# A change to a kernel

A Trainium2 kernel in raw Bass for eight cores. Each change is traced through the code before it is run; then its result is given, and at the end why.

## The inputs

From the reference program:

~~~python
D_MODEL = 1024
BATCH = 8
SEQ = 4096
DEPTH = 1
CHUNK = 64
Q_BLOCK = 128
LRU_WIDTH = 512
LRU_BLOCKS = 8
LRU_BLOCK_DIM = LRU_WIDTH // LRU_BLOCKS
CONV_WIDTH = 4
LRU_C = 8.0
MLA_HEADS = 8
QK_NOPE_DIM = 64
QK_ROPE_DIM = 32
V_HEAD_DIM = 64
Q_LORA_RANK = 384
KV_LORA_RANK = 256
ROPE_THETA = 10000.0
MLA_WIDTH = MLA_HEADS * V_HEAD_DIM
D_MIX = LRU_WIDTH + MLA_WIDTH
IN_COLS = 2 * LRU_WIDTH + Q_LORA_RANK + KV_LORA_RANK + QK_ROPE_DIM
D_FF = 2816
EPS = 1e-6
def setup_inputs(seed: int = 0) -> dict:
    key = jax.random.key(seed)
    ks = iter(jax.random.split(key, 40))
    f32 = jnp.float32
    def nrm(shape, fan_in):
        return jax.random.normal(next(ks), shape, f32) * (fan_in ** -0.5)
    def gain(shape):
        return 1.0 + 0.01 * jax.random.normal(next(ks), shape, f32)
    def bias(shape):
        return 0.01 * jax.random.normal(next(ks), shape, f32)
    L = DEPTH
    x = jax.random.normal(next(ks), (BATCH, SEQ, D_MODEL), f32)
    offset = jax.random.randint(next(ks), (BATCH, 1), 0, 65536, dtype=jnp.int32)
    positions = (offset + jnp.arange(SEQ, dtype=jnp.int32)[None, :]).astype(jnp.int32)
    a0 = jax.random.uniform(next(ks), (L, LRU_WIDTH), f32, 0.9, 0.999)
    sa = a0 ** (1.0 / LRU_C)
    lru_lambda = jnp.log(sa) - jnp.log1p(-sa)
    return {
        "x": x,
        "positions": positions,
        "g_ffn1_pre": gain((L, D_MODEL)),
        "g_ffn1_post": gain((L, D_MODEL)),
        "w_ffn1_gate": nrm((L, D_MODEL, D_FF), D_MODEL),
        "w_ffn1_up": nrm((L, D_MODEL, D_FF), D_MODEL),
        "w_ffn1_down": nrm((L, D_FF, D_MODEL), D_FF),
        "g_mix_pre": gain((L, D_MODEL)),
        "g_mix_post": gain((L, D_MODEL)),
        "w_in": nrm((L, D_MODEL, IN_COLS), D_MODEL),
        "conv_w": nrm((L, CONV_WIDTH, LRU_WIDTH), CONV_WIDTH),
        "conv_b": bias((L, LRU_WIDTH)),
        "w_lru_a": nrm((L, LRU_BLOCKS, LRU_BLOCK_DIM, LRU_BLOCK_DIM), LRU_BLOCK_DIM),
        "b_lru_a": bias((L, LRU_WIDTH)),
        "w_lru_x": nrm((L, LRU_BLOCKS, LRU_BLOCK_DIM, LRU_BLOCK_DIM), LRU_BLOCK_DIM),
        "b_lru_x": bias((L, LRU_WIDTH)),
        "lru_lambda": lru_lambda,
        "q_a_norm": gain((L, Q_LORA_RANK)),
        "w_q_b": nrm((L, Q_LORA_RANK, MLA_HEADS * (QK_NOPE_DIM + QK_ROPE_DIM)), Q_LORA_RANK),
        "kv_a_norm": gain((L, KV_LORA_RANK)),
        "w_kv_b": nrm((L, KV_LORA_RANK, MLA_HEADS * (QK_NOPE_DIM + V_HEAD_DIM)), KV_LORA_RANK),
        "w_out": nrm((L, D_MIX, D_MODEL), D_MIX),
        "g_ffn2_pre": gain((L, D_MODEL)),
        "g_ffn2_post": gain((L, D_MODEL)),
        "w_ffn2_gate": nrm((L, D_MODEL, D_FF), D_MODEL),
        "w_ffn2_up": nrm((L, D_MODEL, D_FF), D_MODEL),
        "w_ffn2_down": nrm((L, D_FF, D_MODEL), D_FF),
    }
~~~

## The kernel

This version passes the check below. Parts that the changes do not touch are left out, as marked.

~~~python
import math
from contextlib import ExitStack
import numpy as np
import concourse.bass as bass
import concourse.mybir as mybir
from concourse.bass_utils import run_bass_kernel_spmd
F32 = mybir.dt.float32
BF16 = mybir.dt.bfloat16
I32 = mybir.dt.int32
AF = mybir.ActivationFunctionType
ALU = mybir.AluOpType
D = 1024
S = 4096
T = 512
NT = S // T
DFF = 2816
EPS = 1e-6
NV = 88
# ... lines 19 to 28 left out
    return c1, float(np.float32(c2)), c3
C1, C2, C3 = _split_2pi()
# ... lines 31 to 37 stand in the diff
def norm_order():
    out = [(("pre", 0), 8)]
    for n in range(NT):
        if n > 0:
            out.append((("prem", n - 1), 8))
        if n < NT - 1:
            out.append((("pre", n + 1), 8))
# ... lines 45 to 54 left out
NORM = {}
# ... lines 56 to 58 left out
    NORM[_m] = len(NORM)
# ... lines 60 to 96 left out
def pre_units(i, v):
    out = []
    if v == 2:
        out.append(("ss", "post", i))
    if v == 14:
        out.append(("ss", "prem", i))
    if 18 <= v < 24:
        out.append(("p", i, v - 18))
    if v == 23:
        out.append(("ss", "q", i))
    if v == 25:
# ... lines 108 to 121 stand in the diff
    if 0 <= n - 2 < NT and SLOTS + s < TAIL:
        out.append((n - 2, SLOTS + s))
    if 0 <= n - 1 < NT and s < TAIL:
        out.append((n - 1, s))
    return out
def unit_order():
    out = [(("ss", "pre", 0), (3, 4, 5, 6))]
    def put(banks, *keys):
        out.extend((key, banks) for key in keys)
    def put_attention(banks, a, t):
        nkc = 4 * (a + 1)
        if t < 8 * nkc:
# ... lines 134 to 140 stand in the diff
            for i, v in active(n, s):
                put((3, 4, 5, 6), *pre_units(i, v))
            if s == 20 and n < NT - 1:
                put((3, 4, 5, 6), ("ss", "pre", n + 1))
    for v in range(TAIL):
# ... lines 146 to 152 stand in the diff
            put((3, 4, 5, 6), ("ss", "postm", 0))
        if v == 42:
            put((3, 4, 5, 6), ("ss", "pre", NT))
    for n in range(NT, NF):
        for s in range(SLOTS):
            a, t0, t1 = ATT.get((n, s), (0, 0, 0))
            banks = (0, 1, 2) if t1 > t0 else (0, 1, 2, 3, 4, 5)
# ... lines 160 to 165 stand in the diff
                if 8 <= s < 12:
                    put(banks, ("w", n - 7, 2 * (s - 8)), ("w", n - 7, 2 * (s - 8) + 1))
                if s == 13:
                    put(banks, ("ss", "postm", n - 7))
                if s == 22:
                    put(banks, ("ss", "pre", n + 1))
    out.append((("ss", "post", NF - 1), (0, 1, 2)))
# ... lines 173 to 201 left out
def build():
# ... lines 203 to 209 left out
    vecs = dram_in("vecs", [128, NV])
# ... lines 211 to 233 left out
    YLd = dram("YLd", [NT, 4, 128, T], BF16)
    x3, h13, h23, out3 = [t.rearrange("(c p) t -> p c t", p=128) for t in (xT, h1, h2, outT)]
    with ExitStack() as es:
# ... lines 237 to 240 left out
        def sems(name, n):
            return [sem("%s%d" % (name, k)) for k in range(n)]
        ROW = 104448
        AR = sb("AR", [128, ROW], BF16)
        VEC = sb("VEC", [128, NV], F32)
        ONES = sb("ONES", [128, 128], BF16)
# ... lines 247 to 249 left out
        HALO = sb("HALO", [128, 12], F32)
# ... lines 251 to 255 left out
        def b16(o, n):
            return AR[:, o:o + n]
# ... lines 258 to 268 left out
        RS = f32(29696, T)
# ... lines 270 to 273 left out
        HI = chunks32(40448, 8)
# ... lines 275 to 284 left out
        CVB = [b16(o + 2560, T) for o in LRU0]
# ... lines 286 to 292 left out
        WKV = b16(88576, 2048)
# ... lines 294 to 297 left out
        QTS = chunks16(97792, 4)
        VS = [b16(99840, 640), b16(100480, 640)]
# ... lines 300 to 307 stand in the diff
        def pt(a, k):
            return b16((ATT1 if a else ATT0) + 4096 + T * (k % 4), T)
        def rec(a):
            return f32((ATT1 if a else ATT0) + 2048, T)[96:128, :]
        def ym(a, c):
            return b16((ATT1 if a else ATT0) + 6144 + T * c, T)
        def yl(a, c):
# ... lines 315 to 321 stand in the diff
        d_vec, d_bd, d_pw, d_tbl = sem("d_vec"), sem("d_bd"), sem("d_pw"), sem("d_tbl")
        d_w0 = sems("d_wa", 8)
        d_wb = sems("d_wb", 8)
        d_w = sems("d_w", 4)
        d_cv = sems("d_cv", 4)
        d_hi = sems("d_hi", 8)
        d_xr7 = sems("d_xr7", 8)
        d_xr = sems("d_xr", 3)
        d_o = sems("d_o", 8)
        d_pos = sems("d_pos", 2)
        d_tb = sems("d_tb", 2)
        d_qts = sems("d_qts", 4)
        d_kts = sems("d_kts", 2)
# ... lines 335 to 340 stand in the diff
        s_sq = sem("s_sq")
        s_add = sem("s_add")
        s_ss = sem("s_ss")
        s_rs = sem("s_rs")
# ... lines 345 to 354 left out
        s_const, s_lt, s_vc = sem("s_const"), sem("s_lt"), sem("s_vc")
# ... lines 356 to 360 left out
        s_qm = sem("s_qm")
# ... lines 362 to 365 left out
        s_yl = sem("s_yl")
        s_y = sem("s_y")
# ... lines 368 to 373 left out
        s_vo = sem("s_vo")
# ... lines 375 to 386 left out
        s_wg = sem("s_wg")
# ... lines 388 to 435 left out
        with nc.Block() as block:
            @block.sync
            def _(e):
                loaded = 0
                def load_input(n, c):
# ... lines 441 to 444 left out
                    e.dma_start(out=HI[c], in_=x3[:, c, n * T:n * T + T]).then_inc(d_hi[c], 16)
                def load_input_again(i, c):
                    e.wait_ge(s_xn, 8 * (i + 1) + c + 1)
                    e.dma_start(out=HI[c], in_=x3[:, c, i * T:i * T + T]).then_inc(d_hi[c], 16)
# ... lines 449 to 453 left out
                def load_residual(kind, i, c):
# ... lines 455 to 459 left out
                    elif k == 0:
                        e.wait_ge(s_ss, NORM[("kv", NT - 1)] + 1)
# ... lines 462 to 517 left out
                def load_table(i):
# ... lines 519 to 521 left out
                    else:
                        e.wait_ge(s_qm, 8 * i)
                    e.dma_start(out=TBL[64:128, :], in_=ropeT[:, i * T:i * T + T]).then_inc(d_tbl, 16)
                def first_part(i, v):
                    if 5 <= v < 13:
# ... lines 527 to 535 stand in the diff
                    store_block(k)
# ... lines 537 to 570 left out
                        store("postm", 0, 2 * (v - 37) + 1)
# ... lines 572 to 577 stand in the diff
                                load_residual("post", n - 1, 1)
# ... lines 579 to 600 left out
            def _(e):
# ... lines 602 to 611 left out
                def first_part(i, v):
                    if v == 26:
                        e.wait_ge(s_kr, i + 1)
                        if i > 0:
                            e.wait_ge(d_krs, 16 * i)
                        ta, tb = QM[0]
                        e.tensor_tensor(out=KRS[64:96, :], in0=ta[64:96, :], in1=tb[64:96, :], op=ALU.add).then_inc(s_kra, 1)
                        e.wait_ge(s_kra, i + 1)
                        e.dma_start(out=KRd[i, :, :], in_=KRS[64:96, :]).then_inc(d_krs, 16)
                    if 28 <= v < 32:
                        for h in (2 * (v - 28), 2 * (v - 28) + 1):
                            ta, tb = QM[h % 2]
                            e.wait_ge(s_qm, 8 * i + h + 1)
                            if 2 * i + h // 4 > 0:
                                e.wait_ge(d_qts[h % 4], 16 * (2 * i + h // 4))
                            e.tensor_tensor(out=QTS[h % 4][64:96, :], in0=ta[64:96, :], in1=tb[64:96, :], op=ALU.add).then_inc(s_qr, 1)
# ... lines 628 to 646 stand in the diff
                    e.wait_ge(d_vs[0], 16 * 2 * (a + 1))
                    e.wait_ge(d_vs[1], 16 * 2 * (a + 1))
                    e.dma_start(out=KT[a][0:64, :, :], in_=KTd[a, :, :, :].rearrange("h p t -> p h t")).then_inc(d_kv[a % 2], 16)
                    e.dma_start(out=KT[a][64:96, :, :], in_=KRd[a, :, :].unsqueeze(1).broadcast_to([32, 8, T])).then_inc(d_kv[a % 2], 16)
                    e.dma_start(out=VV[a], in_=Vd[a, :, :, :].rearrange("s p x -> p s x")).then_inc(d_kv[a % 2], 16)
                def load_queries(a, h):
                    for b in range(4):
                        e.wait_ge(d_qts[b], 16 * 2 * (a + 1))
# ... lines 655 to 663 stand in the diff
                        if k < 30:
# ... lines 665 to 682 left out
                for v in range(TAIL):
                    for i, w in active(NT, v):
                        first_part(i, w)
                    if v == 0:
                        e.wait_ge(s_h, 8 * (NT - 1))
                        load_keys(0)
                        e.wait_ge(s_dn, 16 * NT)
# ... lines 690 to 701 stand in the diff
                    e.wait_ge(s_s, pairs_before(a) + 16 * (a + 1))
# ... lines 703 to 709 left out
            def _(e):
# ... lines 711 to 732 left out
                def score(a, t):
                    h, kc = t // (4 * (a + 1)), t % (4 * (a + 1))
# ... lines 735 to 745 left out
                def value(a, t):
                    nkc = 4 * (a + 1)
                    h, kc = t // nkc, t % nkc
# ... lines 749 to 752 left out
                    e.matmul(ps[0:96, qlo:T], lhsT=values_and_ones(kc, h), rhs=pt(a, t)[:, qlo:T], start=kc == 0, stop=kc == nkc - 1).then_inc(s_pv, 1)
# ... lines 754 to 758 left out
                def main(n, s):
                    a, t0, t1 = ATT.get((n, s), (0, 0, 0))
                    t = t0
                    if s < 22:
                        Wv = wait_block(("gu", n, s))
                        for half in (0, 1):
                            ps = take(("gu"[half], n, s))
                            for kc in range(8):
                                if s == 0 and half == 0:
                                    e.wait_ge(s_xn, 8 * n + kc + 1)
# ... lines 769 to 790 left out
                def project(Wv, o, key, done):
                    ps = take(key)
# ... lines 793 to 800 stand in the diff
                        elif kind == "p":
                            if c == 0:
                                e.wait_ge(s_xm, 8 * i + 8)
                            project(WLAT, 1024 * c, key, s_win)
                        elif kind == "wx":
                            project(WLRU, 2048 * c, key, s_wx)
                        elif kind == "wg":
                            project(WLRU, 2048 * c + 1024, key, s_wg)
                        elif kind == "br":
                            ps = take(key)
                            e.wait_ge(s_cvb, 4 * i + c + 1)
                            e.matmul(ps, lhsT=BD[:, c * 128:c * 128 + 128], rhs=CVB[c % 2], start=True, stop=True)
                        elif kind == "bi":
                            ps = take(key)
                            e.matmul(ps, lhsT=BD[:, 512 + c * 128:640 + c * 128], rhs=CVB[c % 2], start=True, stop=True).then_inc(s_bd, 1)
                        elif kind == "qp":
                            ps = take(key)
                            e.wait_ge(s_qn, 3 * i + 3)
                            for kc in range(3):
                                o = (c * 3 + kc) * 128
                                ins = e.matmul(ps, lhsT=WQ[:, o:o + 128], rhs=QN[kc], start=kc == 0, stop=kc == 2)
                            ins.then_inc(s_qp, 1)
                        elif kind == "kp":
                            ps = take(key)
                            e.wait_ge(s_kvn, 2 * i + 2)
                            for kc in range(2):
                                o = (kc * 4 + c) * 128
                                ins = e.matmul(ps, lhsT=WKV[:, o:o + 128], rhs=KVN[kc], start=kc == 0, stop=kc == 1)
                            ins.then_inc(s_kp, 1)
                        else:
                            ps = take(key)
                            for kc in range(2):
                                ins = e.matmul(ps, lhsT=KVN[kc][:, c * 128:c * 128 + 128], rhs=WKV[:, 1024 + kc * 512:1536 + kc * 512], start=kc == 0, stop=kc == 1)
                            ins.then_inc(s_vp, 1)
                def project_out(a, c):
                    if c % 2 == 0:
                        out_w[0] = wait_block(("wo", a, c // 2))
# ... lines 838 to 845 stand in the diff
                out_w = [None]
                e.wait_ge(s_const, 1)
                sum_up("pre", 0)
                for n in range(NT):
                    for s in range(SLOTS):
                        main(n, s)
                        if n == 1 and s == 18:
# ... lines 853 to 864 stand in the diff
                        project_out(0, v - 24)
                    if v == 34:
                        sum_up("postm", 0)
                    if v == 42:
                        sum_up("pre", NT)
# ... lines 870 to 875 stand in the diff
                            if 8 <= s < 12:
# ... lines 877 to 880 left out
                            if s == 22:
                                sum_up("pre", n + 1)
                sum_up("post", NF - 1)
            @block.scalar
            def _(e):
                ac = Chain()
                def square(m, c, src):
                    if c == 0 and norm_before(m) is not None:
                        e.wait_ge(s_ss, NORM[norm_before(m)] + 1)
                    e.activation(out=squares(m)[c], in_=src, func=AF.Square).then_inc(s_sq, 1)
                def rstd(m, n, dst):
                    k = NORM[m]
                    ps = bank(("ss", m[0], m[1]))
                    e.wait_ge(s_ss, k + 1)
                    e.activation(out=dst, in_=ps, func=AF.Ln, scale=1.0 / n, bias=EPS).then_inc(s_ac, ac.tick())
                    e.wait_ge(s_ac, ac.n)
                    e.activation(out=dst, in_=dst, func=AF.Exp, scale=-0.5).then_inc(s_rs, 1)
                def sines(b):
# ... lines 899 to 902 left out
                    e.activation(out=X, in_=X, func=AF.Sin, scale=VEC[:, 86:87]).then_inc(s_sin, 1)
# ... lines 904 to 929 left out
                def prob(a, t):
                    kc = t % (4 * (a + 1))
# ... lines 932 to 941 left out
                def first_part(i, v):
# ... lines 943 to 972 left out
                    if v == 26:
                        if i > 0:
                            e.wait_ge(s_kvn, 2 * i)
                        rstd(("kv", i), 256, RSKV)
                    if 27 <= v < 31:
                        for h in (2 * (v - 27), 2 * (v - 27) + 1):
                            e.wait_ge(s_qp, 8 * i + h + 1)
# ... lines 980 to 999 stand in the diff
                    if k == 1:
                        e.wait_ge(s_wx, q + 1)
                        e.wait_ge(s_halo, q + 1)
                        e.activation(out=XL[b][:, 3:3 + T], in_=bank(("wx", i, c)), func=AF.Copy).then_inc(s_xl, 1)
                        e.wait_ge(s_wg, q + 1)
                        if q >= 2:
                            e.wait_ge(s_yl, q - 1)
# ... lines 1007 to 1038 stand in the diff
                            J = 22 * n + s
                            e.wait_ge(s_g, J + 1)
# ... lines 1041 to 1047 left out
                        if n < NT - 1:
                            if 15 <= s < 19:
                                for c in (2 * (s - 15), 2 * (s - 15) + 1):
                                    e.wait_ge(d_hi[c], 16 * (input_load(n + 1) + 1))
# ... lines 1052 to 1082 left out
                for n in range(NT, NF):
                    for s in range(SLOTS):
                        a, t0, t1 = ATT.get((n, s), (0, 0, 0))
                        if s < 22:
# ... lines 1087 to 1089 left out
                            half = t0 + 8 * (t1 - t0) // 16
                            probs(a, t0, half)
# ... lines 1092 to 1101 stand in the diff
                                mixer_out(n - 7, 2 * (s - 8) + 1)
                            if s == 15:
# ... lines 1104 to 1121 left out
                rstd(("post", NF - 1), 1024, RS)
            @block.vector
# ... lines 1124 to 1136 stand in the diff
                    e.tensor_scalar(out=GP[:, 16:24], in0=VEC[:, 40:48], scalar1=0.5, scalar2=None, op0=ALU.mult)
                    e.tensor_scalar(out=CL[:, 8:12], in0=VEC[:, 73:77], scalar1=0.5, scalar2=None, op0=ALU.mult)
                    e.tensor_scalar(out=CL[:, 12:16], in0=VEC[:, 77:81], scalar1=0.5, scalar2=None, op0=ALU.mult)
                    Y_, E_, Z_, Z2_, P_, Q_ = (LT[:, 4 * k:4 * k + 4] for k in range(6))
                    e.tensor_scalar(out=Y_, in0=VEC[:, 81:85], scalar1=-1.0, scalar2=None, op0=ALU.mult).then_inc(s_vc, vc.tick())
                    e.wait_ge(s_vc, vc.n)
                    e.tensor_tensor(out=Q_, in0=Y_, in1=VEC[:, 81:85], op=ALU.max).then_inc(s_lt, 1)
                    e.wait_ge(s_ex, 1)
                    e.tensor_scalar(out=Q_, in0=E_, scalar1=2.0, scalar2=None, op0=ALU.add).then_inc(s_vc, vc.tick())
# ... lines 1146 to 1152 left out
                    for kk in (11, 9, 7, 5, 3, 1):
# ... lines 1154 to 1156 left out
                        e.tensor_scalar(out=P_, in0=P_, scalar1=1.0 / kk, scalar2=None, op0=ALU.add).then_inc(s_vc, vc.tick())
# ... lines 1158 to 1161 left out
                    e.scalar_tensor_tensor(out=P_, in0=P_, scalar=2.0, in1=Q_, op0=ALU.mult, op1=ALU.add).then_inc(s_vc, vc.tick())
# ... lines 1163 to 1166 left out
                def add(m, j):
                    A, B = squares(m)[2 * j], squares(m)[2 * j + 1]
                    e.wait_ge(s_sq, SQ0[m] + 2 * j + 2)
                    e.tensor_tensor(out=A, in0=A, in1=B, op=ALU.add).then_inc(s_add, 1)
                def normed(n, c0, c1):
                    H = HI if n < NT else HF
                    e.wait_ge(s_rs, NORM[("pre", n)] + 1)
                    if n > 0:
                        e.wait_ge(s_u, 22 * n)
                    for c in range(c0, c1):
                        g = (0 if n < NT else 32) + c
                        e.scalar_tensor_tensor(out=XN[c], in0=H[c], scalar=VEC[:, g:g + 1], in1=RS, op0=ALU.mult, op1=ALU.mult).then_inc(s_xn, 1)
                def finish(kind, i, c):
# ... lines 1180 to 1188 left out
                    if c == 0:
                        e.wait_ge(s_rs, NORM[(kind, i)] + 1)
                    e.scalar_tensor_tensor(out=HF[c], in0=HF[c], scalar=GP[:, g:g + 1], in1=RS, op0=ALU.mult, op1=ALU.mult).then_inc(s_fn, 1)
                    e.wait_ge(s_fn, 8 * q + c + 1)
                    e.wait_ge(landed, 16 * count)
                    e.tensor_tensor(out=HF[c], in0=HF[c], in1=res, op=ALU.add).then_inc(s_h, 1)
                def angles(b):
# ... lines 1196 to 1199 left out
                    e.tensor_scalar(out=X, in0=X, scalar1=VEC[:, 85:86], scalar2=None, op0=ALU.mult).then_inc(s_vc, vc.tick())
                    e.wait_ge(s_vc, vc.n)
                    e.tensor_scalar(out=K, in0=X, scalar1=1.0 / TWO_PI, scalar2=MAGIC, op0=ALU.mult, op1=ALU.add).then_inc(s_vc, vc.tick())
                    e.wait_ge(s_vc, vc.n)
                    e.tensor_scalar(out=K, in0=K, scalar1=MAGIC, scalar2=None, op0=ALU.subtract).then_inc(s_vc, vc.tick())
                    for c in (C1, C2, C3):
                        e.wait_ge(s_vc, vc.n)
                        e.scalar_tensor_tensor(out=X, in0=K, scalar=-c, in1=X, op0=ALU.mult, op1=ALU.add).then_inc(s_vc, vc.tick())
                    e.wait_ge(s_vc, vc.n)
                    e.tensor_scalar(out=X, in0=X, scalar1=PI_CL, scalar2=-PI_CL, op0=ALU.min, op1=ALU.max).then_inc(s_ang, 1)
                def cosines(b):
# ... lines 1211 to 1215 left out
                    e.tensor_scalar(out=X[64:96, :], in0=K[64:96, :], scalar1=-2.0, scalar2=1.0, op0=ALU.mult, op1=ALU.add).then_inc(s_tab, 1)
                def first_part(i, v):
                    n = i + 1
                    if v == 1:
                        add(("post", i), 3)
                    if 4 <= v < 12:
# ... lines 1222 to 1233 stand in the diff
                    if v == 24:
                        add(("kv", i), 0)
                    if v == 25:
# ... lines 1237 to 1244 left out
                        e.wait_ge(s_rs, NORM[("q", i)] + 1)
                        for c in range(3):
                            e.tensor_tensor(out=QN[c], in0=QN[c], in1=RSQ, op=ALU.mult).then_inc(s_qn, 1)
                    if v == 27:
                        e.wait_ge(s_rs, NORM[("kv", i)] + 1)
                        for c in range(2):
                            e.tensor_tensor(out=KVN[c], in0=KVN[c], in1=RSKV, op=ALU.mult).then_inc(s_kvn, 1)
                    if 27 <= v < 31:
                        for h in (2 * (v - 27), 2 * (v - 27) + 1):
# ... lines 1254 to 1257 left out
                                e.wait_ge(s_kra, i + 1)
                            else:
# ... lines 1260 to 1267 stand in the diff
                    if k == 0:
                        e.tensor_copy(out=XL[b][:, 0:3], in_=HALO[:, 3 * c:3 * c + 3]).then_inc(s_halo, 1)
                    elif k == 2:
                        e.wait_ge(s_xl, q + 1)
                        e.tensor_copy(out=HALO[:, 3 * c:3 * c + 3], in_=XL[b][:, T:T + 3])
                        e.tensor_scalar(out=CV[b], in0=XL[b][:, 0:T], scalar1=VEC[:, 53 + c:54 + c], scalar2=VEC[:, 69 + c:70 + c], op0=ALU.mult, op1=ALU.add).then_inc(s_vc, vc.tick())
                        for w in range(1, 4):
                            e.wait_ge(s_vc, vc.n)
                            ins = e.scalar_tensor_tensor(out=CV[b], in0=XL[b][:, w:w + T], scalar=VEC[:, 53 + 4 * w + c:54 + 4 * w + c], in1=CV[b], op0=ALU.mult, op1=ALU.add)
                            if w < 3:
# ... lines 1278 to 1295 stand in the diff
                        e.tensor_tensor(out=II[b], in0=II[b], in1=RR[b], op=ALU.mult).then_inc(s_vc, vc.tick())
                        e.wait_ge(s_vc, vc.n)
                        e.tensor_tensor_scan(out=CV[b], data0=AA[b], data1=II[b], initial=HS[:, c:c + 1], op0=ALU.mult, op1=ALU.add).then_inc(s_vc, vc.tick())
                        e.wait_ge(s_vc, vc.n)
                        e.tensor_copy(out=HS[:, c:c + 1], in_=CV[b][:, T - 1:T])
                        e.wait_ge(s_gl, q + 1)
                        e.tensor_tensor(out=CVB[b], in0=CV[b], in1=GL[b], op=ALU.mult).then_inc(s_yl, 1)
                def normalise(a, h):
# ... lines 1304 to 1307 left out
                    if hh > 0:
                        e.wait_ge(s_y, hh)
# ... lines 1310 to 1319 left out
                    e.tensor_tensor(out=Y[o + 32:o + 64, :], in0=ps[num + 32:num + 64, :], in1=R, op=ALU.mult).then_inc(s_y, 1)
                def normalise_steps(a, steps):
                    nkc = 4 * (a + 1)
# ... lines 1323 to 1334 stand in the diff
                            J = 22 * n + s
                            e.wait_ge(s_si, J + 1)
# ... lines 1337 to 1367 left out
                for n in range(NT, NF):
                    for s in range(SLOTS):
                        if s < 22:
# ... lines 1371 to 1373 left out
                                e.wait_ge(s_dn, 16 * n)
                            e.scalar_tensor_tensor(out=SG[J % 2], in0=SG[J % 2], scalar=1.0, in1=bank(("g", n, s)), op0=ALU.add, op1=ALU.mult).then_inc(s_sg, 1)
# ... lines 1376 to 1381 stand in the diff
                            if 4 <= s < 8:
                                finish("post", n - 1, 2 * (s - 4))
                                finish("post", n - 1, 2 * (s - 4) + 1)
                        if n < NF - 1:
                            if 9 <= s < 13:
                                add(("postm", n - 7), s - 9)
# ... lines 1388 to 1405 left out
def pack_weights(inp):
    f32 = np.float32
    out = {}
    for f, pre in ((1, "w_ffn1"), (2, "w_ffn2")):
# ... lines 1410 to 1451 left out
    def put(col, v):
        v = np.asarray(v, f32).reshape(-1, 128)
        vec[:, col:col + v.shape[0]] = v.T
# ... lines 1455 to 1468 left out
    wx = np.asarray(inp["w_lru_x"][0], f32)
# ... lines 1470 to 1493 left out
~~~

## The check

Each version is built for the chip and then run in the instruction-level simulator with its race detector on. The run must end, and the outputs must be finite and agree with the reference within bounds. A version can fail by a data race, a semaphore race, a deadlock, NaN or inf, wrong values, a read of memory that it has not written, or a refusal by the build. The simulator fills memory that was never written with NaN and refuses most reads of bytes that still belong to an earlier tile.

## Change 1, to the kernel above

~~~diff
--- before.py
+++ after.py
@@ -31,7 +31,7 @@
 PI_CL = float(np.float32(3.1415925))
 NF = 2 * NT
 SLOTS = 30
-TAIL = 47
+TAIL = 48
 LAG = 3
 def pairs_before(a):
     return 16 * a * (a + 1)
@@ -108,14 +108,20 @@
         out.append(("ss", "kv", i))
     if 26 <= v < 30:
         out += [("qp", i, 2 * (v - 26)), ("qp", i, 2 * (v - 26) + 1)]
-    if 28 <= v < 32:
-        out.append(("kp", i, v - 28))
-    if 32 <= v < 36:
-        out.append(("vp", i, v - 32))
-    if v >= 18 and (v - 18) % 6 == 0 and (v - 18) // 6 < 4:
-        out += [("wx", i, (v - 18) // 6), ("wg", i, (v - 18) // 6)]
-    if v >= 22 and (v - 22) % 6 == 0 and (v - 22) // 6 < 4:
-        out += [("br", i, (v - 22) // 6), ("bi", i, (v - 22) // 6)]
+    if 30 <= v < 34:
+        out.append(("kp", i, v - 30))
+    if 34 <= v < 38:
+        out.append(("vp", i, v - 34))
+    if i < NT - 1:
+        out += lru_units(i, v - 18)
+    return out
+def lru_units(i, w):
+    out = []
+    for c in range(4):
+        if w == 6 * c:
+            out += [("wx", i, c), ("wg", i, c)]
+        if w == 6 * c + 5:
+            out += [("br", i, c), ("bi", i, c)]
     return out
 def active(n, s):
     out = []
@@ -134,7 +140,7 @@
             put(banks, ("s", a, t))
         if t >= LAG and (t - LAG) % nkc == 0:
             h = (t - LAG) // nkc
-            put((7,) if a == 0 else (6 + h % 2,), ("pv", a, h))
+            put((2, 7) if a == 0 else (6 + h % 2,), ("pv", a, h))
     for n in range(NT):
         for s in range(SLOTS):
             put((0, 1, 2, 7), *([("g", n, s), ("u", n, s)] if s < 22 else [("d", n, s - 22)]))
@@ -146,7 +152,7 @@
         for i, w in active(NT, v):
             put((3, 4, 5, 6), *pre_units(i, w))
         for t in tail_steps(v):
-            put_attention((0, 1, 2), 0, t)
+            put_attention((0, 1), 0, t)
         if 24 <= v < 32:
             put((0, 1, 2), ("w", 0, v - 24))
         if v == 34:
@@ -160,6 +166,8 @@
             put(banks, *([("g", n, s), ("u", n, s)] if s < 22 else [("d", n, s - 22)]))
             for t in range(t0, t1):
                 put_attention((3, 4, 5), a, t)
+            if n == NT:
+                put(banks, *lru_units(NT - 1, s))
             if s == 2 and n > NT:
                 put(banks, ("ss", "post", n - 1))
             if n < NF - 1:
@@ -300,8 +308,9 @@
         SQL = chunks16(101120, 5)
         KV0 = 40448
         KVN0 = 6656
-        KT = [b16(KV0 + KVN0 * b, 4096).rearrange("p (h t) -> p h t", h=8) for b in range(NT)]
-        VV = [b16(KV0 + KVN0 * b + 4096, 2560).rearrange("p (s x) -> p s x", s=4) for b in range(NT)]
+        KVP = [KV0 + KVN0 * b for b in (0, 1, 7, 2, 3, 4, 5, 6)]
+        KT = [b16(KVP[b], 4096).rearrange("p (h t) -> p h t", h=8) for b in range(NT)]
+        VV = [b16(KVP[b] + 4096, 2560).rearrange("p (s x) -> p s x", s=4) for b in range(NT)]
         ATT0, ATT1 = 0, 93696
         def qt(a):
             return b16(ATT1 if a else ATT0, 4096).rearrange("p (h t) -> p h t", h=8)
@@ -315,7 +324,7 @@
             return b16((ATT1 if a else 8192) + T * c, T)
         def values_and_ones(kc, h):
             o = 640 * (kc % 4) + 160 * (h // 2) + 64 * (h % 2)
-            return b16(KV0 + KVN0 * (kc // 4) + 4096 + o, 96)
+            return b16(KVP[kc // 4] + 4096 + o, 96)
         def both_heads(V):
             ap = V[:, 0:64]
             return bass.AP(ap.tensor, ap.offset, [[ROW, 128], [160, 4], [96, 2], [1, 64]])
@@ -335,6 +344,7 @@
         d_krs = sem("d_krs")
         d_vs = sems("d_vs", 2)
         d_yls = sems("d_yls", 2)
+        d_yl7 = sems("d_yl7", 2)
         d_kv = sems("d_kv", 2)
         d_q = sems("d_q", 2)
         d_yl = sem("d_yl")
@@ -527,9 +537,9 @@
                         store("post", i, v - 5)
                     if v == 20:
                         load_table(i)
+                e.dma_start(out=VEC[:], in_=vecs[:, :]).then_inc(d_vec, 16)
                 for c in range(8):
                     load_input(0, c)
-                e.dma_start(out=VEC[:], in_=vecs[:, :]).then_inc(d_vec, 16)
                 load_pos(0)
                 load_pos(1)
                 for k in range(38):
@@ -572,6 +582,10 @@
                 for n in range(NT, NF):
                     for s in range(SLOTS):
                         load_blocks(BLOCK[slot_block(n, s)] + 3)
+                        c, w = divmod(SLOTS * (n - NT) + s - 12, 6)
+                        if w == 0 and 0 <= c < 4:
+                            e.wait_ge(s_yl, 4 * (NT - 1) + c + 1)
+                            e.dma_start(out=YLd[NT - 1, c, :, :], in_=CVB[c % 2]).then_inc(d_yl7[c % 2], 16)
                         if n > NT:
                             if s == 3:
                                 load_residual("post", n - 1, 0)
@@ -628,19 +642,32 @@
                             e.wait_ge(s_qr, 8 * i + h + 1)
                             e.wait_ge(s_qt, 8 * i + h + 1)
                             e.dma_start(out=QTd[i, h, :, :], in_=QTS[h % 4][0:96, :]).then_inc(d_qts[h % 4], 16)
-                    if 30 <= v < 34:
-                        j = v - 30
+                    if 32 <= v < 36:
+                        j = v - 32
                         e.wait_ge(s_kt, 4 * i + j + 1)
                         e.dma_start(out=KTd[i, 2 * j:2 * j + 2, :, :].rearrange("h p t -> (h p) t"), in_=KTS[j % 2]).then_inc(d_kts[j % 2], 16)
-                    if 34 <= v < 38:
-                        s = v - 34
+                    if 36 <= v < 40:
+                        s = v - 36
                         e.wait_ge(s_vo, 4 * i + s + 1)
                         e.dma_start(out=Vd[i, s, :, :], in_=VS[s % 2]).then_inc(d_vs[s % 2], 16)
-                    if v >= 28 and (v - 28) % 6 == 0 and (v - 28) // 6 < 4:
-                        c = (v - 28) // 6
+                    if i < NT - 1 and v >= 29 and (v - 29) % 6 == 0 and (v - 29) // 6 < 4:
+                        c = (v - 29) // 6
                         e.wait_ge(s_yl, 4 * i + c + 1)
                         e.dma_start(out=YLd[i, c, :, :], in_=CVB[c % 2]).then_inc(d_yls[c % 2], 16)
                 def load_keys(a):
+                    if a == 2:
+                        e.wait_ge(s_qm, 8 * NT)
+                        e.wait_ge(s_vo, 4 * NT)
+                    if a == 3:
+                        e.wait_ge(d_kts[0], 16 * 2 * NT)
+                        e.wait_ge(d_kts[1], 16 * 2 * NT)
+                        e.wait_ge(d_krs, 16 * NT)
+                        e.wait_ge(s_wg, 4 * (NT - 1) + 1)
+                    if a == 4:
+                        e.wait_ge(s_wg, 4 * NT)
+                    if a == 5:
+                        e.wait_ge(d_yl7[0], 32)
+                        e.wait_ge(d_yl7[1], 32)
                     e.wait_ge(d_kts[0], 16 * 2 * (a + 1))
                     e.wait_ge(d_kts[1], 16 * 2 * (a + 1))
                     e.wait_ge(d_krs, 16 * (a + 1))
@@ -655,9 +682,14 @@
                     e.dma_start(out=qt(a)[0:96, h:h + 4, :], in_=QTd[a, h:h + 4, :, :].rearrange("h p t -> p h t")).then_inc(d_q[h // 4], 16)
                 def load_yl(a):
                     for b in (0, 1):
-                        e.wait_ge(d_yls[b], 16 * 2 * (a + 1))
+                        if a < NT - 1:
+                            e.wait_ge(d_yls[b], 16 * 2 * (a + 1))
+                        else:
+                            e.wait_ge(d_yl7[b], 32)
                     for c in range(4):
                         e.dma_start(out=yl(a, c), in_=YLd[a, c, :, :]).then_inc(d_yl, 16)
+                for c in range(8):
+                    e.wait_ge(d_hi[c], 16)
                 for k in range(38):
                     if k >= 8:
                         e.wait_ge(d_wb[k % 8], 16 * (k // 8))
@@ -690,12 +722,11 @@
                         load_queries(0, 0)
                         load_queries(0, 4)
                         load_yl(0)
-                    if v == 38:
+                    if v == 40:
                         e.wait_ge(s_vo, 4 * NT)
                         load_keys(1)
                         load_queries(1, 0)
                         load_queries(1, 4)
-                e.wait_ge(s_yl, 4 * NT)
                 for a in range(1, NT):
                     if a < NT - 1:
                         load_keys(a + 1)
@@ -793,8 +824,8 @@
                     for kc in range(8):
                         ins = e.matmul(ps, lhsT=Wv[:, o + 128 * kc:o + 128 * kc + 128], rhs=XM[kc], start=kc == 0, stop=kc == 7)
                     ins.then_inc(done, 1)
-                def first_part(i, v):
-                    for key in pre_units(i, v):
+                def units(i, keys):
+                    for key in keys:
                         kind, _, c = key
                         if kind == "ss":
                             sum_up(key[1], key[2])
@@ -838,8 +869,9 @@
                     ps = take(("w", a, c))
                     if c == 0:
                         e.wait_ge(d_yl, 64 * (a + 1))
-                        e.wait_ge(s_y, 8 * a + 8)
                     for kc in range(8):
+                        if c == 0 and kc >= 4:
+                            e.wait_ge(s_y, 8 * a + 2 * (kc - 4) + 2)
                         o = ((c % 2) * 8 + kc) * 128
                         ins = e.matmul(ps, lhsT=out_w[0][:, o:o + 128], rhs=yl(a, kc) if kc < 4 else ym(a, kc - 4), start=kc == 0, stop=kc == 7)
                     ins.then_inc(s_wo, 1)
@@ -853,12 +885,12 @@
                             e.wait_ge(d_pw, 64)
                             e.wait_ge(d_bd, 16)
                         for i, v in active(n, s):
-                            first_part(i, v)
+                            units(i, pre_units(i, v))
                         if s == 20 and n < NT - 1:
                             sum_up("pre", n + 1)
                 for v in range(TAIL):
                     for i, w in active(NT, v):
-                        first_part(i, w)
+                        units(i, pre_units(i, w))
                     for t in tail_steps(v):
                         attention(0, t)
                     if 24 <= v < 32:
@@ -870,6 +902,8 @@
                 for n in range(NT, NF):
                     for s in range(SLOTS):
                         main(n, s)
+                        if n == NT:
+                            units(NT - 1, lru_units(NT - 1, s))
                         if s == 2 and n > NT:
                             sum_up("post", n - 1)
                         if n < NF - 1:
@@ -980,20 +1014,21 @@
                             if 2 * i + h // 4 > 0:
                                 e.wait_ge(d_qts[h % 4], 16 * (2 * i + h // 4))
                             e.activation(out=QTS[h % 4][0:64, :], in_=bank(("qp", i, h))[0:64, :], func=AF.Copy).then_inc(s_qt, 1)
-                    if 29 <= v < 33:
-                        j = v - 29
+                    if 31 <= v < 35:
+                        j = v - 31
                         e.wait_ge(s_kp, 4 * i + j + 1)
                         if 2 * i + j // 2 > 0:
                             e.wait_ge(d_kts[j % 2], 16 * (2 * i + j // 2))
                         e.activation(out=KTS[j % 2], in_=bank(("kp", i, j)), func=AF.Copy).then_inc(s_kt, 1)
-                    if 33 <= v < 37:
-                        s = v - 33
+                    if 35 <= v < 39:
+                        s = v - 35
                         e.wait_ge(s_vp, 4 * i + s + 1)
                         if 2 * i + s // 2 > 0:
                             e.wait_ge(d_vs[s % 2], 16 * (2 * i + s // 2))
                         e.activation(out=both_heads(VS[s % 2]), in_=bank(("vp", i, s)).rearrange("p (j e d) -> p j e d", j=4, e=2), func=AF.Copy).then_inc(s_vo, 1)
-                    for c in range(4):
-                        lru_step(i, c, v - 18 - 6 * c)
+                    if i < NT - 1:
+                        for c in range(4):
+                            lru_step(i, c, v - 18 - 6 * c)
                 def lru_step(i, c, k):
                     q = 4 * i + c
                     b = c % 2
@@ -1007,32 +1042,34 @@
                         e.activation(out=GL[b], in_=bank(("wg", i, c)), func=AF.Gelu_apprx_tanh).then_inc(s_gl, 1)
                     elif k == 3:
                         e.wait_ge(s_cv, q + 1)
-                        if 2 * i + c // 2 > 0:
+                        if i == NT - 1 and c >= 2:
+                            e.wait_ge(d_yl7[b], 16)
+                        elif 2 * i + c // 2 > 0:
                             e.wait_ge(d_yls[b], 16 * (2 * i + c // 2))
                         e.activation(out=CVB[b], in_=CV[b], func=AF.Copy).then_inc(s_cvb, 1)
-                    elif k == 5:
+                    elif k == 6:
                         e.wait_ge(s_bd, q + 1)
                         e.activation(out=RR[b], in_=bank(("br", i, c)), func=AF.Tanh, scale=0.5, bias=CL[:, 8 + c:9 + c])
                         e.activation(out=II[b], in_=bank(("bi", i, c)), func=AF.Tanh, scale=0.5, bias=CL[:, 12 + c:13 + c]).then_inc(s_th, 1)
-                    elif k == 7:
+                    elif k == 8:
                         e.wait_ge(s_sig, q + 1)
                         e.activation(out=AA[b], in_=RR[b], func=AF.Tanh, scale=CL[:, 4 + c:5 + c]).then_inc(s_ac, ac.tick())
                         e.wait_ge(s_ac, ac.n)
                         e.activation(out=RR[b], in_=RR[b], func=AF.Exp, scale=CL[:, c:c + 1]).then_inc(s_ea, 1)
-                    elif k == 9:
+                    elif k == 10:
                         e.wait_ge(s_em, q + 1)
                         e.activation(out=RR[b], in_=RR[b], func=AF.Ln, scale=-1.0).then_inc(s_ac, ac.tick())
                         e.wait_ge(s_ac, ac.n)
                         e.activation(out=RR[b], in_=RR[b], func=AF.Exp, scale=0.5).then_inc(s_mu, 1)
+                for c in range(8):
+                    e.wait_ge(d_hi[c], 16)
+                    square(("pre", 0), c, HI[c])
+                rstd(("pre", 0), 1024, RS)
                 e.wait_ge(s_lt, 1)
                 e.activation(out=LT[:, 4:8], in_=LT[:, 20:24], func=AF.Exp, scale=-1.0).then_inc(s_ex, 1)
                 e.wait_ge(s_lt, 2)
                 sines(0)
                 sines(1)
-                for c in range(8):
-                    e.wait_ge(d_hi[c], 16)
-                    square(("pre", 0), c, HI[c])
-                rstd(("pre", 0), 1024, RS)
                 for n in range(NT):
                     for s in range(SLOTS):
                         if s < 22:
@@ -1092,10 +1129,16 @@
                             e.wait_ge(s_g, J + 1)
                             e.wait_ge(s_hid, J - 1)
                             e.activation(out=SG[J % 2], in_=bank(("g", n, s)), func=AF.Tanh, scale=0.5).then_inc(s_si, 1)
+                            if n == NT:
+                                for c in range(4):
+                                    lru_step(NT - 1, c, s - 6 * c)
                             probs(a, half, t1)
                             if s == 3 and n > NT:
                                 e.wait_ge(s_xn, 8 * n + 8)
                                 rstd(("post", n - 1), 1024, RS)
+                        elif n == NT:
+                            for c in range(4):
+                                lru_step(NT - 1, c, s - 6 * c)
                         if n < NF - 1:
                             if 8 <= s < 12:
                                 mixer_out(n - 7, 2 * (s - 8))
@@ -1124,13 +1167,12 @@
             def _(e):
                 vc = Chain()
                 def constants():
-                    e.memset(ONES[:], 1.0)
                     e.memset(b16(99840, 1280), 1.0)
                     e.memset(MA[0:1, 0:64], 0.0)
                     e.memset(MA[0:1, 64:128], 1.0)
                     e.memset(MB[0:1, :], -30000.0)
                     e.memset(HS[:], 0.0)
-                    e.memset(HALO[:], 0.0).then_inc(s_const, 1)
+                    e.memset(HALO[:], 0.0)
                     e.wait_ge(d_vec, 16)
                     e.tensor_scalar(out=GP[:, 0:8], in0=VEC[:, 8:16], scalar1=0.5, scalar2=None, op0=ALU.mult)
                     e.tensor_scalar(out=GP[:, 8:16], in0=VEC[:, 24:32], scalar1=1.0, scalar2=None, op0=ALU.mult)
@@ -1222,12 +1264,11 @@
                         finish("post", i, v - 4)
                     if v in (7, 9, 11, 13):
                         add(("prem", i), (v - 7) // 2)
-                    if v in (16, 17):
-                        if v == 16:
-                            e.wait_ge(s_rs, NORM[("prem", i)] + 1)
-                            if i > 0:
-                                e.wait_ge(s_wg, 4 * i)
-                        for c in range(4 * (v - 16), 4 * (v - 16) + 4):
+                    if v == 16:
+                        e.wait_ge(s_rs, NORM[("prem", i)] + 1)
+                        if i > 0:
+                            e.wait_ge(s_wg, 4 * i)
+                        for c in range(8):
                             e.scalar_tensor_tensor(out=XM[c], in0=HF[c], scalar=VEC[:, 16 + c:17 + c], in1=RS, op0=ALU.mult, op1=ALU.mult).then_inc(s_xm, 1)
                     if v == 21:
                         add(("q", i), 0)
@@ -1260,8 +1301,9 @@
                                 e.wait_ge(s_qr, 8 * i + h - 1)
                             e.tensor_tensor(out=ta[64:96, :], in0=qp[64:96, :], in1=TBL[64:96, :], op=ALU.mult)
                             e.tensor_tensor(out=tb[64:96, :], in0=qp[96:128, :], in1=TBL[96:128, :], op=ALU.mult).then_inc(s_qm, 1)
-                    for c in range(4):
-                        lru_step(i, c, v - 18 - 6 * c)
+                    if i < NT - 1:
+                        for c in range(4):
+                            lru_step(i, c, v - 18 - 6 * c)
                 def lru_step(i, c, k):
                     q = 4 * i + c
                     b = c % 2
@@ -1278,18 +1320,18 @@
                                 ins.then_inc(s_vc, vc.tick())
                             else:
                                 ins.then_inc(s_cv, 1)
-                    elif k == 6:
+                    elif k == 7:
                         e.wait_ge(s_th, q + 1)
                         e.tensor_scalar(out=RR[b], in0=RR[b], scalar1=0.5, scalar2=0.5, op0=ALU.mult, op1=ALU.add)
                         e.tensor_scalar(out=II[b], in0=II[b], scalar1=0.5, scalar2=0.5, op0=ALU.mult, op1=ALU.add).then_inc(s_sig, 1)
-                    elif k == 8:
+                    elif k == 9:
                         e.wait_ge(s_ea, q + 1)
                         e.scalar_tensor_tensor(out=RR[b], in0=RR[b], scalar=1.0, in1=AA[b], op0=ALU.add, op1=ALU.mult).then_inc(s_vc, vc.tick())
                         e.wait_ge(s_vc, vc.n)
                         e.tensor_scalar(out=AA[b], in0=RR[b], scalar1=1.0, scalar2=None, op0=ALU.add).then_inc(s_vc, vc.tick())
                         e.wait_ge(s_vc, vc.n)
                         e.scalar_tensor_tensor(out=RR[b], in0=RR[b], scalar=2.0, in1=RR[b], op0=ALU.add, op1=ALU.mult).then_inc(s_em, 1)
-                    elif k == 10:
+                    elif k == 11:
                         e.tensor_tensor(out=II[b], in0=II[b], in1=CV[b], op=ALU.mult).then_inc(s_vc, vc.tick())
                         e.wait_ge(s_vc, vc.n)
                         e.wait_ge(s_mu, q + 1)
@@ -1323,12 +1365,14 @@
                     for t in steps:
                         if t >= LAG and (t - LAG) % nkc == nkc - 1:
                             normalise(a, (t - LAG) // nkc)
+                e.memset(ONES[:], 1.0).then_inc(s_const, 1)
+                for j in range(4):
+                    add(("pre", 0), j)
+                e.wait_ge(d_vec, 16)
+                normed(0, 0, 8)
                 constants()
                 angles(0)
                 angles(1)
-                for j in range(4):
-                    add(("pre", 0), j)
-                normed(0, 0, 8)
                 for n in range(NT):
                     for s in range(SLOTS):
                         if s < 22:
@@ -1376,6 +1420,9 @@
                             e.wait_ge(s_sg, J - 22 * NT + 1)
                             e.wait_ge(s_u, J + 1)
                             e.scalar_tensor_tensor(out=HID[s], in0=SG[J % 2], scalar=0.5, in1=bank(("u", n, s)), op0=ALU.mult, op1=ALU.mult).then_inc(s_hid, 1)
+                        if n == NT:
+                            for c in range(4):
+                                lru_step(NT - 1, c, s - 6 * c)
                         if n > NT:
                             if s == 1:
                                 add(("post", n - 1), 3)
~~~

### Trace

1. Hunks, in order.
 - `TAIL` goes to 48. kp moves to v 30-33 and vp to v 34-37. `lru_units` puts wx/wg at w=6c and br/bi at 6c+5; tile 7's go into n=NT.
 - pv of a=0 uses banks (2,7). Tail scores use (0,1).
 - `KVP` permutes the KT/VV places.
 - `d_yl7` is new, with sync stores at slots 12+6c. VEC is loaded first.
 - gpsimd stores shift, `load_keys` gains waits, `d_hi` waits are added, and the `s_yl` wait is removed.
 - PE: `units`, and s_y waits staged per kc.
 - ACT and Vector: lru steps renumbered; tile 7 runs inside n=NT; the start is reordered; XM is written whole at v=16.

2. LRU cadence. Vector k=0 and k=2, ACT k=1 and k=3, PE br/bi at 5, ACT 6, Vector 7, ACT 8, Vector 9, ACT 10, Vector 11. Each producer comes at an earlier k. Chain c spans v 18+6c to 29+6c, and the next chain on the same b starts at 30+6c. For c=3 the end is v=47, inside `range(48)`. The gpsimd store at v=29+6c meets Vector k=11 at 29+6c.

3. kp/vp. PE kp at 30+j, ACT at 31+j, DMA at 32+j. ACT j=2 (v=33) waits for `d_kts[0]` of j=0, issued at v=32. The vp chain is 34/35/36, and s=2 (ACT v=37) waits for the DMA of v=36. The tail's `if v == 40` comes after the last VS store at 39. No cycle.

4. Can the heavier slots lock the four banks (3,4,5,6)? At v=29 PE issues qp6, qp7, br1, bi1; at v=30 kp0, wx2, wg2. The qp banks are emptied by ACT and Vector at v=30, and br1/bi1 by ACT k=6 at v=30. Neither needs a PE unit of v=30. At v=35-36 the units are vp1, br2, bi2, then vp2, wx3, wg3; ACT at v=36 reads vp1 and br2, produced at 35. It advances.

5. Tile 7 in n=NT. PE's order is `main`, then `units`; `unit_order` puts g/u, attention, then lru, so the orders agree. In slot 0 with three banks: g0, u0, wx, wg, then g1, u1. If u1 falls on wx's bank, the release is ACT's k=1 of slot 1, which follows the tanh of g1 and `probs(a, t0, half)`. Those are scores that PE issues beside g, if the steps are spread evenly over the sixteen matmuls, as the `half` formula suggests. XL needs `s_halo`, from Vector slot 0. Closed on the printed lines.

6. Slots 22 and up: ACT takes the `elif n == NT` arm. c=3 has br at 23, ACT 6 at 24, ACT 10 at 28 and Vector 11 at 29, the last slot. ACT prints its attention `probs` only under `s < 22`; whether the d slots have attention too, and so take three banks or six, stands in left-out lines. With three, br3/bi3 may have to wait for d22.

7. CVB stores of tile 7. `d_yls[b]` totals 7 tiles × 2 × 16 = 224. ACT c=0 and c=1 wait for 16*(14+0)=224, which is met. c=2 and c=3 wait for `d_yl7[b]` 16; sync issued c=0 at slot 12, and ACT k=3 of c=2 is slot 15. The second store follows `s_yl` 31, so 16 can only mean the first. `load_yl(7)` waits for 32; tiles 0 to 6 want at most 224. `divmod(30*(n-8)+s-12, 6)` gives c=3 at n=9, s=0, and negative c is filtered. Sync's wait at slot 12 is met by Vector slot 11, whose weights were queued three blocks ahead.

8. Removed: `e.wait_ge(s_yl, 4 * NT)`. It protected the key places. Places: 40448+6656b. a=2 now takes 87040-93696, which holds WKV (88576-90624) and neighbours. `s_vo` 32 follows the last vp, and `s_qm` 64 follows all qp. a=3 takes 53760-60416 after full `d_kts`, `d_krs` and `s_wg` 29. a=4 takes 60416-67072 after `s_wg` 32, and a=5 onward wait for `d_yl7` 32, behind all LRU work. Is 29 enough for a=3? That holds if only WLRU's first column block reaches below 60416 and XM and BD lie elsewhere. Their offsets are left out. A 8192-element WLRU at 58880, two 7168-element LRU sets, XM of 4096 and WQ of 3072 would end exactly at WKV's 88576, which fits these waits. Not proven, but coherent.

9. Could `load_keys(2)`, now earlier, mix its `d_kv[0]` increments with load 0's? gpsimd waited for `s_vo` 32 at v=40. PE issues the last vp at v=37, after attention 0, which must finish for `project_out` from v=24. Load 0 was therefore consumed first. Ordered.

10. `values_and_ones` uses `KVP[kc // 4] + 4096 + o`, the same base as VV. No other printed user of `KV0 + KVN0 * b` remains.

11. pv banks (2,7) for a=0, scores on (0,1): score t needs prob t-2, while value trails by 3. ACT's prob needs its score and, since `pt` has four buffers, from t=4 on the value of t-4, which PE issues before score t. `project_out` takes bank 2 after release by normalise. The s_y thresholds are 8a+2, 4, 6, 8, the heads of ym chunk kc-4; the last equals the old value.

12. Start-up. Vector: the ONES memset raises `s_const`, then adds wait for `s_sq`. ACT squares first, PE sums, ACT rstd, and `normed` runs with `d_vec` waited. ACT then waits for `s_lt`, which Vector raises in `constants`. No circle. Are MA, MB and the VS ones still ordered, now after `s_const`? PE and ACT reach them only after later Vector increments (s_hid, s_kvn), and ScalarE/VectorE queues are strict FIFO as the Trainium skill's PSUM page says. HALO and HS are Vector's own, and Vector's waits for `s_vc` in `constants` come between their memsets and their use. X and K of `angles` appear to stay alive into the tile loop for cosines, so an overlap with XN or the squares would have existed before too.

13. gpsimd's new `d_hi[c] >= 16`: the second load of HI follows `s_xn` 9+c, hence tile 0's matmuls, whose weight blocks follow this wait. XM at v=16: PE's first p unit at v=18 needs `s_xm` 8i+8, as before; `s_wg` 4i covers the previous tile's readers.

14. Weighing. No printed line gives a certain fault. The riskiest access is the key load of a=3 over 53760-60416 while tile 7's LRU still runs. `e.wait_ge(s_wg, 4 * (NT - 1) + 1)` closes it if the left-out offsets are as inferred; otherwise a data race would come first. The forecast is a pass.

Verdict before the run: it passes the check (chance of passing: 72 in 100).

### Result

The version passed the check. It also gave the right result on a Trainium2 chip.

## Why change 1 passed

A near version deadlocked:

~~~text
DeadlockException: Deadlock detected!
simulate(): machine quiescent with 5 timeline(s) still parked — deadlock:
  Core 0: ACT waits for PE, PE waits for ACT.
  Core 0: ACT is stuck at I-22044 (EventSemaphore, just before kernel.py:1080): s_g (Sem185) is 44 and must be >= 45. PE I-5030 (Matmult, kernel.py:801) would add 1, but comes 20 instructions after I-5010, where PE is stuck; 307 more instructions would add to it.
  Core 0: PE is stuck at I-5010 (EventSemaphore, just before kernel.py:846): s_qt (Sem211) is 6 and must be >= 7. ACT I-22049 (Activation, kernel.py:1016) would add 1, but comes 5 instructions after I-22044, where ACT is stuck; 57 more instructions would add to it.
[cut]
~~~

From that version to this one (the hunks that bear on the fault; 2 others are left out):

~~~diff
--- before.py
+++ after.py
@@ -109,8 +109,8 @@
     if 26 <= v < 30:
         out += [("qp", i, 2 * (v - 26)), ("qp", i, 2 * (v - 26) + 1)]
-    if 28 <= v < 32:
-        out.append(("kp", i, v - 28))
-    if 32 <= v < 36:
-        out.append(("vp", i, v - 32))
+    if 30 <= v < 34:
+        out.append(("kp", i, v - 30))
+    if 34 <= v < 38:
+        out.append(("vp", i, v - 34))
     if i < NT - 1:
         out += lru_units(i, v - 18)
@@ -1015,12 +1015,12 @@
                                 e.wait_ge(d_qts[h % 4], 16 * (2 * i + h // 4))
                             e.activation(out=QTS[h % 4][0:64, :], in_=bank(("qp", i, h))[0:64, :], func=AF.Copy).then_inc(s_qt, 1)
-                    if 29 <= v < 33:
-                        j = v - 29
+                    if 31 <= v < 35:
+                        j = v - 31
                         e.wait_ge(s_kp, 4 * i + j + 1)
                         if 2 * i + j // 2 > 0:
                             e.wait_ge(d_kts[j % 2], 16 * (2 * i + j // 2))
                         e.activation(out=KTS[j % 2], in_=bank(("kp", i, j)), func=AF.Copy).then_inc(s_kt, 1)
-                    if 33 <= v < 37:
-                        s = v - 33
+                    if 35 <= v < 39:
+                        s = v - 35
                         e.wait_ge(s_vp, 4 * i + s + 1)
                         if 2 * i + s // 2 > 0:
@@ -1130,9 +1130,12 @@
                             e.wait_ge(s_hid, J - 1)
                             e.activation(out=SG[J % 2], in_=bank(("g", n, s)), func=AF.Tanh, scale=0.5).then_inc(s_si, 1)
+                            if n == NT:
+                                for c in range(4):
+                                    lru_step(NT - 1, c, s - 6 * c)
                             probs(a, half, t1)
                             if s == 3 and n > NT:
                                 e.wait_ge(s_xn, 8 * n + 8)
                                 rstd(("post", n - 1), 1024, RS)
-                        if n == NT:
+                        elif n == NT:
                             for c in range(4):
                                 lru_step(NT - 1, c, s - 6 * c)
~~~

The deciding place is the four PSUM banks `(3, 4, 5, 6)` in slot v=29. `pre_units` issues there qp6, qp7, br1 and bi1: four units, four banks. kp stays out because of `if 30 <= v < 34:`.

The near version had `if 28 <= v < 32:`, so v=29 held qp6, qp7, kp1, br1 and bi1: five units. Counting the printed lines down to 846 puts PE's stop at the `bi` matmul, the fifth unit. It waits for `s_qt` 7, the copy of head 6 that empties its bank.

ACT makes that copy at v=30, which for tile 0 is slot n=2, s=0. ACT first waits there for `s_g` >= 45, since J = 22*2+0 and the wait is J+1. PE issues that gate matmul only after bi1. Each engine waits for the other, as the message says.

The deciding rule comes from the code and message: an in-order engine may not need, before its next main unit, a bank that the other engine empties only after that unit. The repair moves kp out of v=29, and ACT's `KTS` copy of kp moved with its producer to `if 31 <= v < 35:`.

The trace in hindsight. The forecast was right. Step 4 decided it: it listed v=29 as "qp6, qp7, br1, bi1" and placed their readers at v=30, and the recount agrees. It did not note that one unit more would fill the banks past four, which is the near fault. One sentence of step 13 is false: the second load of HI does not follow `s_xn` 9+c. `normed` for tile 1 raises that count and reads tile 1 from HI, so the second load must come before it. The printed wait for 9+c belongs to `load_input_again` of tile 0, a later load, and the wait of the second load stands in left-out lines. The other steps show no false statement against the printed lines.

Step 5 rested on left-out attention lines; placing `lru_step` before `probs(a, half, t1)` likely avoids a similar cycle over wx's bank (not run alone). Step 6 left the d slots open; step 8 guessed at the arena offsets, step 11 at the bank release and step 12 at the `angles` buffers.

The simulator's pass settles for its schedule the doubts of steps 5, 6 and 8; the chip gave the right result.

To carry over. When units are moved between slots that share a few PSUM banks, count the units per slot against the banks, and check that the reader freeing each reused bank does not first wait for a matmul issued later on the same PE queue.
